# A change to a kernel

A Trainium2 kernel in raw Bass. Each change is traced through the code before it is run; then its result is given, and at the end why.

## The inputs

From the reference program:

~~~python
D_MODEL = 1024
BATCH = 1
SEQ = 256
DEPTH = 1
DEC_BATCH = 1
DEC_SEQ = 512
PAST_LEN = 128
N_META = 16
EPS = 1e-6
D_FF = 2816
SSD_D_INNER = D_MODEL
SSD_HEADDIM = 64
SSD_HEADS = SSD_D_INNER // SSD_HEADDIM
SSD_GROUPS = 4
SSD_STATE = 128
SSD_CONV = 5
SSD_CHUNK = 128
SSD_GN = SSD_GROUPS * SSD_STATE
SSD_CONV_DIM = SSD_D_INNER + 2 * SSD_GN
HG_WIDTH = D_MODEL
HG_HEADDIM = 128
HG_HEADS = HG_WIDTH // HG_HEADDIM
HG_CHUNK = 64
IN_WIDTHS = (SSD_D_INNER, SSD_CONV_DIM, 2 * SSD_HEADS, HG_WIDTH, 2 * HG_WIDTH, HG_WIDTH, HG_WIDTH, 2 * D_MODEL)
IN_COLS = sum(IN_WIDTHS)
kernel_name = 'hybrid_ssd_hgrn2_bidir_encoder'
_drawn_inputs = setup_inputs
def setup_inputs(seed: int = 0) -> dict:
    key = jax.random.key(seed)
    ks = jax.random.split(key, 26)
    nrm = lambda k, shape, scale: jax.random.normal(k, shape, jnp.float32) * scale
    gain = lambda k, shape: 1.0 + 0.05 * jax.random.normal(k, shape, jnp.float32)
    dt0 = jnp.exp(jax.random.uniform(ks[0], (DEPTH, 2, SSD_HEADS), jnp.float32, np.log(1e-3), np.log(1e-1)))
    return {
        'x_prompt': nrm(ks[1], (BATCH, SEQ, D_MODEL), 1.0),
        'x_sample': nrm(ks[2], (DEC_BATCH, DEC_SEQ, D_MODEL), 1.0),
        'meta_tokens': nrm(ks[3], (N_META, D_MODEL), 1.0),
        'ffn1_norm': gain(ks[4], (DEPTH, D_MODEL)),
        'ffn1_w_gate_up': nrm(ks[5], (DEPTH, D_MODEL, 2 * D_FF), D_MODEL ** -0.5),
        'ffn1_w_down': nrm(ks[6], (DEPTH, D_FF, D_MODEL), D_FF ** -0.5),
        'mix_norm': gain(ks[7], (DEPTH, D_MODEL)),
        'w_in': nrm(ks[8], (DEPTH, D_MODEL, IN_COLS), D_MODEL ** -0.5),
        'ssd_conv_w': nrm(ks[9], (DEPTH, SSD_CONV, SSD_CONV_DIM), SSD_CONV ** -0.5),
        'ssd_conv_b': nrm(ks[10], (DEPTH, SSD_CONV_DIM), 0.02),
        'ssd_dt_bias': dt0 + jnp.log(-jnp.expm1(-dt0)),
        'ssd_a_log': jnp.log(jax.random.uniform(ks[11], (DEPTH, 2, SSD_HEADS), jnp.float32, 1.0, 16.0)),
        'ssd_d': gain(ks[12], (DEPTH, SSD_HEADS)),
        'ssd_norm': gain(ks[13], (DEPTH, SSD_D_INNER)),
        'ssd_w_proj': nrm(ks[14], (DEPTH, SSD_D_INNER, D_MODEL), SSD_D_INNER ** -0.5),
        'hg_lb_table': nrm(ks[15], (2, DEPTH + 1, HG_WIDTH), 0.1),
        'hg_norm': gain(ks[16], (DEPTH, HG_WIDTH)),
        'hg_w_proj': nrm(ks[17], (DEPTH, HG_WIDTH, D_MODEL), HG_WIDTH ** -0.5),
        'w_out': nrm(ks[18], (DEPTH, D_MODEL, D_MODEL), D_MODEL ** -0.5),
        'ffn2_norm': gain(ks[19], (DEPTH, D_MODEL)),
        'ffn2_w_gate_up': nrm(ks[20], (DEPTH, D_MODEL, 2 * D_FF), D_MODEL ** -0.5),
        'ffn2_w_down': nrm(ks[21], (DEPTH, D_FF, D_MODEL), D_FF ** -0.5),
        'final_norm': gain(ks[22], (D_MODEL,)),
    }
def setup_inputs(seed=0):
    import zlib
    import numpy as np
    out = dict(_drawn_inputs(seed))
    spreads = {}
    factors = {'ssd_conv_b': 3.891,
     'ssd_d': 5.606,
     'hg_lb_table': 8.0,
     'hg_norm': 4.17,
     'ffn2_norm': 3.323}
    for name, (base, spread) in spreads.items():
        noise = np.random.default_rng([zlib.crc32(name.encode()), seed]).standard_normal(out[name].shape)
        drawn = base * np.exp(spread * noise) if base else spread * noise
        out[name] = __import__('jax').numpy.asarray(drawn.astype(out[name].dtype))
    for name, factor in factors.items():
        out[name] = (out[name] * factor).astype(out[name].dtype)
    return out
~~~

## The kernel

This version passes the check below. Parts that the changes do not touch are left out, as marked.

~~~python
from contextlib import ExitStack
import concourse.bass as bass
from concourse import mybir
P = 128
F32 = mybir.dt.float32
F32R = mybir.dt.float32r
I32 = mybir.dt.int32
ALU = mybir.AluOpType
ACT = mybir.ActivationFunctionType
D = 1024
KT = D // P
D_FF = 2816
N_META, N_P, N_S = 16, 256, 512
NT = N_META + N_P + N_S
NX = N_P + N_S
HEADS, GROUPS, HPG, STATE, PD = 16, 4, 4, 128, 64
# ... lines 17 to 22 left out
Z0, X0, B0, C0, DT0 = 0, D, 2 * D, 2 * D + 512, 3 * D
HQ0 = DT0 + 2 * HEADS
HF0, HI0, HG0, GA0 = HQ0 + D, HQ0 + 3 * D, HQ0 + 4 * D, HQ0 + 5 * D
FF_GROUPS = [(0, 8), (8, 7), (15, 7)]
assert FF_GROUPS[-1][0] + FF_GROUPS[-1][1] == D_FF // P
CI = 2 + N_META + N_P + 2 + N_META + N_S + 2
CO = CI - (TAPS - 1)
CO_META = [0, N_META + N_P + 2]
NC = NX // P
CP = N_P // P
CO_CHUNK = [N_META + P * c + (0 if c < CP else 2 + N_META) for c in range(NC)]
META = NC
FFN_JOBS = sum(2 * n + KT for _, n in FF_GROUPS)
J_DT = FFN_JOBS
J_SSD = J_DT + 1
J_PA = J_SSD + 6 * GROUPS
J_HG = J_PA + 2 * KT
J_PB = J_HG + 5 * HH
# ... lines 41 to 46 stand in the diff
    return ((c0, SPLIT), (SPLIT, NT))
class Tally:
    def __init__(self, eng, sem):
        self.eng, self.sem, self.n, self.stride, self.i, self.start = eng, sem, 0, 0, None, 0
    def add(self, ins):
        ins.then_inc(self.sem, 1)
        self.n += 1
    def wait(self, back=0):
        self.eng.wait_ge(self.sem, lin(self.n - back, self.stride, self.i))
    def enter(self, i, stride):
        self.i, self.stride, self.start = i, stride, self.n
    def leave(self, trips):
        assert self.n - self.start == self.stride, (self.n - self.start, self.stride)
        self.n = self.start + self.stride * trips
        self.i, self.stride = None, 0
def build(nc, x_prompt, x_sample, meta_tokens, ffn1_norm, ffn1_w_gate_up, ffn1_w_down, mix_norm, w_in,
          ssd_conv_w, ssd_conv_b, ssd_dt_bias, ssd_a_log, ssd_d, ssd_norm, ssd_w_proj, hg_lb_table,
          hg_norm, hg_w_proj, w_out, ffn2_norm, ffn2_w_gate_up, ffn2_w_down, final_norm, y_prompt, y_sample):
    ctx = ExitStack()
    with ctx:
        def sb(name, shape, dt=F32, where=ctx):
            return where.enter_context(nc.sbuf_tensor(name, shape, dt))
        def sem(name):
            return ctx.enter_context(nc.semaphore(name))
        xh = sb("xh", [P, KT, NT], F32R)
        xl = sb("xl", [P, KT, NT], F32R)
        raw = [sb(f"raw{s}", [P, KT, P]) for s in range(2)]
        whi = [sb(f"whi{s}", [P, KT, P], F32R) for s in range(2)]
        wlo = [sb(f"wlo{s}", [P, KT, P], F32R) for s in range(2)]
# ... lines 76 to 103 left out
        norm_w = {n: vec_b[:, KT * k:KT * (k + 1)] for k, n in enumerate(["ffn1", "mix", "ssd", "hg", "ffn2", "final"])}
# ... lines 105 to 128 left out
        m_a = scope(lambda new: dict(lo=new("ya_lo", [P, KT, NX], F32R), _pad=new("pad_a", [P, KT * N_META]),
                                     hi=new("ya_hi", [P, KT, NX], F32R)))
        m_h = scope(lambda new: dict(
# ... lines 132 to 136 left out
            lo=new("hlo", [P, 2, 2]), nw=new("hnw", [P, 1]), turn=new("turn", [P, NC]),
# ... lines 138 to 140 left out
        m_b = scope(lambda new: dict(lo=new("yb_lo", [P, KT, NX], F32R), _pad=new("pad_b", [P, KT * N_META]),
                                     hi=new("yb_hi", [P, KT, NX], F32R), mh=new("mh", [P, KT, NX], F32R),
# ... lines 143 to 152 left out
        dif, osq = rs, acc[:, 0:NX]
        slot = [ctx.enter_context(nc.psum_tensor(f"slot{s}", [P, 2 * BANK], F32)) for s in range(2)]
        aux2 = [ctx.enter_context(nc.psum_tensor(f"aux{s}", [P, 2 * BANK], F32)) for s in range(2)]
        out_ps = slot + aux2
        aux = [aux2[b // 2][:, BANK * (b % 2):BANK * (b % 2 + 1)] for b in range(4)]
        h_spill = nc.dram_tensor("h_spill", (P, KT, NX), F32, kind="Internal").ap()
        m_spill = nc.dram_tensor("m_spill", (KT, P, NX), F32, kind="Internal").ap()
        vec_in = sem("vec_in")
        const_ok = sem("const_ok")
        vec_mm = sem("vec_mm")
        lb_sub, lb_exp, dec_ok = sem("lb_sub"), sem("lb_exp"), sem("dec_ok")
        vec_ok = sem("vec_ok")
        x_in = [sem(f"x_in{s}") for s in range(2)]
# ... lines 166 to 172 stand in the diff
        sq_ok, acc_ok = sem("sq_ok"), sem("acc_ok")
        norm_mm, rs_ln, rs_ok = sem("norm_mm"), sem("rs_ln"), sem("rs_ok")
        tmp_ok, xh_ok = sem("tmp_ok"), sem("xh_ok")
        xn_ok = [sem("xn_even"), sem("xn_odd")]
        spill_out, spill_in = sem("spill_out"), sem("spill_in")
        dve_step, act_step, pool_step = sem("dve_step"), sem("act_step"), sem("pool_step")
        dt_exp, dt_ok, dt_mm, dt_tok, dt_sum, dt_dec, dt_all = (
            sem(n) for n in ("dt_exp", "dt_ok", "dt_mm", "dt_tok", "dt_sum", "dt_dec", "dt_all"))
        z_ok, conv_ok, co_ok, tr_mm, tr_ok = (sem(n) for n in ("z_ok", "conv_ok", "co_ok", "tr_mm", "tr_ok"))
        gat_ok, xw_ok, up_mm, up_ok = sem("gat_ok"), sem("xw_ok"), sem("up_mm"), sem("up_ok")
        off_mm, off_ok, yoff_ok = sem("off_mm"), sem("off_ok"), sem("yoff_ok")
        rh_ok, rl_ok, seg_mm, exp_ok = sem("rh_ok"), sem("rl_ok"), sem("seg_mm"), sem("exp_ok")
        cb_mm, cbm_ok, wy_ok = sem("cb_mm"), sem("cbm_ok"), sem("wy_ok")
        xdt_ok, y_mm, yz_ok, ya_ok = sem("xdt_ok"), sem("y_mm"), sem("yz_ok"), sem("ya_ok")
        pa_hi, pa_lo = sem("pa_hi"), sem("pa_lo")
        pm_out, m_in = [sem("pm_out0"), sem("pm_out1")], [sem("m_in0"), sem("m_in1")]
        f_ok, ln_ok, bc_ok, d_ok, e_ok, k_ok, q_ok = (sem(n) for n in ("f_ok", "ln_ok", "bc_ok", "d_ok", "e_ok", "k_ok", "q_ok"))
        ht_mm, ht_ok, kv_mm, kv_ok, a_mm, am_ok, o_mm = (
            sem(n) for n in ("ht_mm", "ht_ok", "kv_mm", "kv_ok", "a_mm", "am_ok", "o_mm"))
        osq_ok, os_mm, ors_ln, ors_ok, yb_ok = (sem(n) for n in ("osq_ok", "os_mm", "ors_ln", "ors_ok", "yb_ok"))
        mg_ok, mh_ok, ml_ok = sem("mg_ok"), sem("mh_ok"), sem("ml_ok")
        out_mm, out_ok = sem("out_mm"), [sem("out_ok0"), sem("out_ok1")]
        out_done = [sem("out_done0"), sem("out_done1")]
# ... lines 196 to 200 left out
        def wait(eng, sem_, n, v, G):
            if G[1] is not None or v + n * G[0] > 0:
                eng.wait_ge(sem_, lin(v + n * G[0], n, G[1]))
        H_BANKS = [[(0, -1)], [(1, 3), (1, 11)], [(0, 0), (0, 4), (1, 2), (1, 10)], [(0, 1), (0, 5), (1, 1), (1, 9)],
                   [(0, 2), (0, 6), (1, 8)], [(0, 7), (1, 7)], [(0, 8), (1, 6)], [(0, 9), (1, 5)], [(0, 10)]]
        H_UPD = [v for b in H_BANKS for v in b]
        H_END = [sum(map(len, H_BANKS[:u + 1])) for u in range(len(H_BANKS))]
        X_TILES = [(meta_tokens, 0, N_META, 0)] + [(x_prompt[0], P * c, P, N_META + P * c) for c in range(CP)] + \
            [(x_sample[0], P * c, P, N_META + N_P + P * c) for c in range(NC - CP)]
        FFNS = [(0, f1, 0, ffn1_w_gate_up[0], ffn1_w_down[0]), (J_FF2, f2, N_META, ffn2_w_gate_up[0], ffn2_w_down[0])]
        def ffn_groups(j0):
            out = []
            for n, (f, k) in enumerate(FF_GROUPS):
# ... lines 214 to 225 stand in the diff
            rows = lambda v: v.rearrange("a (t p) -> (a t) p", p=P)
            for k in range(TAPS):
                sp.dma_start(f1["va"][16 * k:16 * (k + 1), :], ssd_conv_w[0, k].rearrange("(t p) -> t p", p=P)).then_inc(vec_in, 16)
            sp.dma_start(f1["va"][80:96, :], rows(ssd_conv_b)).then_inc(vec_in, 16)
            sp.dma_start(f1["va"][96:128, :], hg_lb_table.rearrange("d l (t p) -> (d l t) p", p=P)).then_inc(vec_in, 16)
            for k, v in enumerate((ffn1_norm, mix_norm, ssd_norm, hg_norm, ffn2_norm)):
                sp.dma_start(f1["vb"][KT * k:KT * (k + 1), :], rows(v)).then_inc(vec_in, 16)
            sp.dma_start(f1["vb"][5 * KT:6 * KT, :], final_norm.rearrange("(t p) -> t p", p=P)).then_inc(vec_in, 16)
            sp.dma_start(dtb[:, :], ssd_dt_bias.rearrange("a d h -> (d h) a")).then_inc(vec_in, 16)
            sp.dma_start(alog[:, :], ssd_a_log.rearrange("a d h -> (d h) a")).then_inc(vec_in, 16)
            sp.dma_start(drow[:, :], ssd_d.broadcast_to([P, HEADS])).then_inc(vec_in, 16)
            for n, (src, r, k, _) in enumerate(X_TILES):
                if n >= 2:
                    sp.wait_ge(x_mm, n - 1)
                sp.dma_start(f1["io"][n % 2][0:k, :], src[r:r + k, :]).then_inc(x_in[n % 2], 16)
                if n < 2:
                    load(FFNS[0][3][:, D_FF * n:D_FF * n + P], KT, n)
            def ffn(j0, _m, _c0, w_gu, w_down):
                for n, f, k, jg, jd in ffn_groups(j0):
                    first = 1 if jg == 0 else 0
                    with sp.Fori(first, k) as i:
                        load(w_gu[:, at(i, P, f * P)], KT, jg if jg >= 2 else 2, 2, i if jg >= 2 else i - 1)
                        load(w_gu[:, at(i, P, f * P + D_FF)], KT, jg + 1 if jg >= 2 else 3, 2, i if jg >= 2 else i - 1)
                    with sp.Fori(0, KT // 2) as i:
                        for c in range(2):
                            load(w_down[P * f:P * (f + k), at(i, 2 * P, c * P)], k, jd + c, 2, i)
# ... lines 252 to 265 stand in the diff
                        load(W[:, at(i, 2 * P, off + a * P)], KT, J_HG + 5 * a + c, 10, i)
            with sp.Fori(0, KT // 2) as i:
                for c in range(2):
                    load(W[:, at(i, 2 * P, GA0 + D + c * P)], KT, J_PB + c, 4, i)
                for c in range(2):
                    load(hg_w_proj[0][:, at(i, 2 * P, c * P)], KT, J_PB + 2 + c, 4, i)
            with sp.Fori(0, KT // 2) as i:
                for c in range(2):
                    load(w_out[0][:, at(i, 2 * P, c * P)], KT, J_WO + c, 2, i)
            ffn(*FFNS[1])
            for c in range(NC):
                dst = y_prompt[0] if c < CP else y_sample[0]
                r = P * c if c < CP else P * (c - CP)
                sp.wait_ge(out_ok[c % 2], c // 2 + 1)
                sp.dma_start(dst[r:r + P, :], f2["io"][c % 2][:, :]).then_inc(out_done[c % 2], 16)
            for s in range(2):
                sp.wait_ge(out_done[s], 16 * (NC // 2))
        @block.tensor
# ... lines 284 to 290 stand in the diff
                    for t in range(k):
                        if ready:
                            if q == 0:
                                pe.wait_ge(ready[0], ready[2] + t)
                            if q == len(order) - 1:
                                low = ready[1]
                                if isinstance(low, list):
                                    pe.wait_ge(low[t % 2], (ready[2] - 1) // 2 + t // 2 + 1)
                                else:
                                    pe.wait_ge(low, ready[2] + t)
                        for p, (w, x) in enumerate(products):
                            for u, v in halves(c0):
                                mm = pe.matmul(slot[b][:, PC + u:PC + v], w[b][:, t, :], x[:, t, u + off:v + off],
                                               start=(t == 0 and p == 0 and q == 0),
                                               stop=(t == k - 1 and q == len(order) - 1 and p == len(products) - 1))
                mm.then_inc(dense_done, 1)
# ... lines 307 to 311 left out
            def ffn(j0, m, c0, r, nf):
                for n, f, k, jg, jd in ffn_groups(j0):
                    if n == 0:
                        for c in range(2):
                            job(KT, xh, xl, c0, 0, jg + c, ready=(xh_ok, xn_ok, KT * r + 1), late=(c == 0))
                    with pe.Fori(1 if n == 0 else 0, k) as i:
                        for c in range(2):
                            job(KT, xh, xl, c0, 0, jg + c, 2, i)
                    with pe.Fori(0, KT // 2) as i:
                        for c in range(2):
                            job(k, m["ah"], m["al"], c0, 0, jd + c, 2, i, (a_hi_ok, a_ok, nf + f + 1))
# ... lines 323 to 326 left out
            for n, (_, _, k, _) in enumerate(X_TILES):
# ... lines 328 to 338 left out
            job(KT, xh, xl, 0, 0, J_DT, ready=(xh_ok, xn_ok, KT + 1), late=True)
            dtf, daf = m_dt[5], m_dt[6]
            def dt_part():
                pe.wait_ge(rs_ln, 2)
                pe.wait_ge(dt_ok, 2)
                for c in range(NC + 1):
                    k, t = (P, N_META + P * c) if c < NC else (N_META, 0)
                    for q, v in enumerate((dtf, daf)):
# ... lines 347 to 368 left out
            def ssd_states(G):
                wait(pe, yz_ok, 2 * NC, 0, G)
                wait(pe, tr_ok, NC + 2, NC + 2, G)
                for n, (d, c) in enumerate(S_UPD):
                    q, k = (c - META, N_META) if c >= META else (c + 2, P)
                    wait(pe, xw_ok, len(S_UPD), n + 1, G)
                    if n == 8:
                        wait(pe, up_ok, len(S_UPD), 2, G)
                    h = 2 * P * (n % 2)
                    mm = pe.matmul(aux[UP_BANK[n // 2]][:, h:h + 2 * P], m_s["xbt"][0:k, q, 2 * P:3 * P], xws[n][0:k, :],
                                   start=True, stop=True)
                    if n % 2:
                        mm.then_inc(up_mm, 1)
                wait(pe, up_ok, len(S_UPD), len(S_UPD), G)
                wait(pe, co_ok, 4, 4, G)
                wait(pe, tr_ok, NC + 2, NC + 2, G)
                for c in range(NC):
                    t = CO_CHUNK[c]
                    mm = pe.matmul(aux[2 + c // 4][:, P * (c % 4):P * (c % 4 + 1)], m_s["co"][2][:, t:t + P], m_s["co"][3][:, t:t + P],
                                   start=True, stop=True)
                mm.then_inc(cb_mm, 1)
                for c in range(NC):
                    if c >= 2:
                        wait(pe, off_ok, NC, c - 1, G)
                    t = CO_CHUNK[c]
                    for d in range(2):
                        if not (d == 1 and c in (CP - 1, NC - 1)):
                            mm = pe.matmul(aux[c % 2][:, 2 * P * d:2 * P * (d + 1)], m_s["co"][3][:, t:t + P], m_s["prev"][d][:, c, :],
                                           start=True, stop=True)
                    mm.then_inc(off_mm, 1)
            def ssd_step(k, G):
# ... lines 400 to 403 left out
                for u in units:
# ... lines 405 to 409 left out
                    for p, v in enumerate((m_s["rh"], m_s["rl"])):
# ... lines 411 to 423 left out
                                mm = pe.matmul(aux[3][PD * (hh % 2):PD * (hh % 2 + 1), h:h + P], m_s["xdt"][c % 2][d][:, PD * hh:PD * (hh + 1)],
                                               m_s["e"][(2 * c + d) % 4][:, hh, :], start=False, stop=(d == 1), skip_group_check=True)
                if outs:
                    mm.then_inc(y_mm, 1)
            def ssd_job(c, G):
                job(KT, xh, xl, 0 if c < 4 else N_META, 0, J_SSD + 6 * G[0] + c, 6, G[1])
            first = (0, None)
            for c in range(5):
                ssd_job(c, first)
                if c == 2:
                    dt_part()
            pe.wait_ge(dt_all, 1)
# ... lines 436 to 456 stand in the diff
            for k in range(2, 5):
                ssd_step(k, last)
            norm_sum(2, N_META)
            for c in range(2, 4):
                job(KT, m_a["hi"], m_a["lo"], N_META, -N_META, J_PA + c, ready=(pa_hi, pa_lo, 1), late=(c == 2))
            with pe.Fori(1, KT // 2) as i:
                gated(J_PA, m_a["hi"], m_a["lo"], (pa_hi, pa_lo, 1), i)
            def hg_job(j, c, i=None):
                job(KT, xh, xl, 0 if c < 3 else N_META, 0, J_HG + 5 * j + c, 10, i)
            def hg_turn(j, i=None):
                s = j % 2
                pe.wait_ge(k_ok, lin(4 * (j + 1), 8, i))
                pe.wait_ge(ors_ln, lin(j, 2, i))
                pe.wait_ge(yb_ok, lin(j, 2, i))
                for n, (v, blocks) in enumerate(((m_h["v"][s], (0, 1, 2, 3)), (m_h["v"][s], (4, 5, META)),
# ... lines 472 to 475 left out
                    for q, c in enumerate(blocks):
# ... lines 477 to 479 left out
            def hg_states(j, first, last, i=None):
                pe.wait_ge(ht_ok, lin(6 * j + 6, 12, i))
                for u in range(first, last):
                    if u >= 4:
                        pe.wait_ge(kv_ok, lin(len(H_UPD) * j + H_END[u - 4], 2 * len(H_UPD), i))
                    for q, (d, c) in enumerate(H_BANKS[u]):
# ... lines 486 to 536 left out
            with pe.Fori(0, HH // 2 - 1) as i:
# ... lines 538 to 540 left out
            job(KT, xh, xl, N_META, 0, J_PB)
# ... lines 542 to 544 left out
            job(KT, xh, xl, N_META, 0, J_PB + 1)
            hg_sums(HH - 1)
            for c in range(2, 4):
                job(KT, m_b["hi"], m_b["lo"], N_META, -N_META, J_PB + c, ready=(pa_hi, pa_lo, KT + 1), late=(c == 2))
            with pe.Fori(1, KT // 2) as i:
                gated(J_PB, m_b["hi"], m_b["lo"], (pa_hi, pa_lo, KT + 1), i)
            with pe.Fori(0, KT // 2) as i:
                for c in range(2):
                    job(KT, m_b["mh"], m_b["ml"], N_META, -N_META, J_WO + c, 2, i, (mh_ok, ml_ok, 1))
# ... lines 554 to 570 left out
        def _(act):
            own = Tally(act, act_step)
            def split(s, n=0, i=None):
# ... lines 574 to 576 left out
                act.activation(whi[s % 2][:, :, :], raw[s % 2][:, :, :], ACT.Copy).then_inc(w_hi, 1)
# ... lines 578 to 586 left out
            def normed(r, c0):
                for t in range(KT):
                    act.wait_ge(tmp_ok, KT * r + t + 1)
                    act.activation(xh[:, t, c0:], nb[t % 4][:, c0:], ACT.Copy).then_inc(xh_ok, 1)
# ... lines 591 to 593 left out
            def down(m, c0, s, r, last):
                def pair(s, i, end=False):
                    for c in range(2):
                        if not (end and c == 1):
                            split(s + c + 1, 2, i)
                        if last:
                            act.wait_ge(slot_free[(s + c) % 2], lin((s + c) // 2 + 1, 1, i))
                            t = c if i is not None else KT - 2 + c
                            square(m["h"][:, t, c0:] if i is None else m["h"][:, bass.ds(i * 2 + c, 1), c0:],
                                   c, r, c0, t, 2, i)
                if s + KT == JOBS:
                    with act.Fori(0, KT // 2 - 1) as i:
                        pair(s, i)
                    pair(s + KT - 2, None, True)
                else:
                    with act.Fori(0, KT // 2) as i:
                        pair(s, i)
            def ffn(j0, m, c0, r):
                for n, f, k, jg, jd in ffn_groups(j0):
                    with act.Fori(0, k) as i:
# ... lines 614 to 623 left out
            for n, (_, _, k, t) in enumerate(X_TILES):
# ... lines 625 to 651 left out
            def ssd_split(c, G):
                split(J_SSD + 6 * G[0] + c + 1, 6, G[1])
            def ssd_read(c, G):
                s = J_SSD + 6 * G[0] + c
# ... lines 656 to 692 left out
            with act.Fori(0, GROUPS - 1) as g:
                G, N = (0, g), (1, g)
                for k in range(4):
                    ssd_split(k, N)
                    if k:
                        convolved(k - 1, N)
                    ssd_read(k, N)
                    ssd_step(k, G)
                ssd_split(4, N)
                convolved(3, N)
                ssd_turn(N)
                ssd_read(4, N)
                ssd_split(5, N)
                ssd_read(5, N)
            def parts(hi, src, ready):
                act.wait_ge(ready, KT)
                for t in range(KT):
                    act.activation(hi[:, t, :], src[:, t, :], ACT.Copy).then_inc(pa_hi, 1)
            def sigmoid(s, c, i=None):
                read_out(s + c, 4, i, gate[c], ACT.Sigmoid, N_META)
            last = (GROUPS - 1, None)
            split(J_PA + 1)
            ssd_step(0, last)
            ssd_step(1, last)
            split(J_PA + 2)
            ssd_step(2, last)
            ssd_step(3, last)
            act.wait_ge(yz_ok, 2 * NC * GROUPS)
            sigmoid(J_PA, 0)
            sigmoid(J_PA, 1)
            split(J_PA + 3)
            parts(m_a["hi"], m_s["ya"], ya_ok)
            rms(2, N_META)
            split(J_PA + 4)
            with act.Fori(1, KT // 2) as i:
                split(J_PA + 1, 4, i)
                sigmoid(J_PA, 0, i)
                split(J_PA + 2, 4, i)
                sigmoid(J_PA, 1, i)
                split(J_PA + 3, 4, i)
                split(J_PA + 4, 4, i)
# ... lines 734 to 759 left out
            def hg_turn(j, i=None):
                vt, kt = m_h["vt"], m_h["kt"]
                for n, (dst, c, m) in enumerate(((vt, 0, 0), (vt, 4, 1), (kt[0], 0, 0), (kt[0], 4, 1), (kt[1], 0, 0), (kt[1], 4, 0))):
# ... lines 763 to 805 left out
            with act.Fori(0, HH // 2 - 1) as i:
# ... lines 807 to 819 left out
            def merged(c, i):
                act.wait_ge(mg_ok, lin(c + 1, 2, i))
                act.activation(m_b["mh"][:, c:c + 1, :] if i is None else m_b["mh"][:, bass.ds(i * 2 + c, 1), :], prod[c], ACT.Copy).then_inc(mh_ok, 1)
            parts(m_b["hi"], m_h["yb"], yb_ok)
# ... lines 824 to 826 left out
            with act.Fori(1, KT // 2) as i:
# ... lines 828 to 846 left out
        def _(dve):
# ... lines 848 to 858 left out
            def normed(h, w, r, q, c0):
                dve.wait_ge(rs_ok, r + 1)
                def low(t):
                    dve.wait_ge(xh_ok, KT * q + t + 1)
                    dve.tensor_tensor(xl[:, t, c0:], nb[t % 4][:, c0:], xh[:, t, c0:].bitcast(F32), ALU.subtract).then_inc(xn_ok[1], 1)
                for t in range(KT):
# ... lines 865 to 868 left out
                    if t in (2, 4, 6):
                        low(t - 1)
                low(KT - 1)
            def down(m, c0, s, r, last, scale):
                with dve.Fori(0, KT // 2) as i:
# ... lines 874 to 880 left out
            def ffn(j0, m, c0, r, nf):
                for n, f, k, jg, jd in ffn_groups(j0):
                    with dve.Fori(0, k) as i:
# ... lines 884 to 890 left out
                        dve.tensor_tensor(m["al"][:, bass.ds(i, 1), c0:], m["p"][:, c0:], m["ah"][:, bass.ds(i, 1), c0:].bitcast(F32),
                                          ALU.subtract).then_inc(a_ok, 1)
# ... lines 893 to 901 left out
            for q in range(2):
                ins = dve.tensor_tensor(lbs[:, 1 + q], lbt[:, :, q, :], lbs[:, 0], ALU.subtract)
# ... lines 904 to 919 left out
            for n, (_, _, k, t) in enumerate(X_TILES):
# ... lines 921 to 952 left out
            dve.wait_ge(dt_mm, 1)
            both = aux[0][:, 0:64 * NC].rearrange("p (c q h) -> p c q h", q=2, h=2 * HEADS)
            flat = lambda v: v.rearrange("p c d h -> p c (d h)")
            dve.tensor_copy(flat(da_t[:, 0:NC]), both[:, :, 1, :]).then_inc(dt_tok, 1)
            dve.tensor_copy(flat(da_t[0:N_META, NC:NC + 1]), aux[0][0:N_META, 64 * NC + 32:64 * NC + 64]).then_inc(dt_tok, 1)
            dve.tensor_copy(flat(dt_t[:, 0:NC]), both[:, :, 0, :]).then_inc(dt_tok, 1)
            dve.tensor_copy(flat(dt_t[0:N_META, NC:NC + 1]), aux[0][0:N_META, 64 * NC:64 * NC + 32]).then_inc(dt_tok, 1)
            dve.wait_ge(dt_tok, 4)
            one(dve.tensor_copy(da_hi[:, :, :, :], da_t[:, 0:NC]))
            own.add(dve.tensor_tensor(da_lo[:, :, :, :], da_t[:, 0:NC], da_hi[:, :, :, :].bitcast(F32), ALU.subtract))
            dve.wait_ge(dt_dec, 4)
            own.add(dve.tensor_tensor(w_t[0:N_META, META, 0, :], w_t[0:N_META, META, 0, :], dt_t[0:N_META, META, 0, :], ALU.mult))
# ... lines 965 to 970 stand in the diff
            U = len(S_UPD)
            ca, prev = m_s["ca"], m_s["prev"]
            def some(v, step, n, G, off=0):
                a = step * G[0] + off
                return v[..., a:a + n] if G[1] is None else v[..., bass.ds(G[1] * step + a if a else (G[1] + 1) * step - step, n)]
            def conv_vectors(G):
                wait(dve, co_ok, 4, 0, G)
                for c, (step, n, off) in ((0, (2, 2, 0)), (2, (1, 1, 8)), (3, (1, 1, 12))):
                    own.add(dve.tensor_copy(m_s["gw"][:, :, c:c + n], some(cw, step, n, G, off)))
                own.wait()
            def convolve(c, G):
                s = J_SSD + 6 * G[0] + c
# ... lines 983 to 986 left out
                for k in range(1, TAPS):
                    ins = dve.scalar_tensor_tensor(ca[:, :], ci[:, k:k + CO], m_s["gw"][:, k, c:c + 1], ca[:, :], ALU.mult, ALU.add)
                    if k < TAPS - 1:
                        one(ins)
                ins.then_inc(conv_ok, 1)
            def scan_vectors(G):
                wait(dve, rl_ok, 2 * NC, 0, G)
                wait(dve, xw_ok, U, 0, G)
                wait(dve, xdt_ok, 2 * NC, 0, G)
                for dst, src in (("gd", drow), ("gdt", dt_t[:, 0:NC]), ("gcd", cd_t), ("gec", ec_t),
                                 ("gah", da_hi[:, :, :, :].bitcast(F32)), ("gal", da_lo[:, :, :, :].bitcast(F32))):
                    own.add(dve.tensor_copy(m_s[dst][...], some(src, HPG, HPG, G)))
# ... lines 999 to 1005 stand in the diff
                        dst = prev[d][:, 0 if c == META else CP if c > META else c - 1, :]
                        wait(dve, up_mm, U // 2, n // 2 + 1, G)
                        dve.tensor_copy(dst, up).then_inc(up_ok, 1)
                    else:
                        dst = prev[d][:, c + 1 if d == 0 else c - 1, :]
                        wait(dve, up_ok, U, n, G)
# ... lines 1012 to 1017 stand in the diff
                    for d in range(1 + two):
                        ins = dve.tensor_tensor(heads4(prev[d][:, c, :]), heads4(aux[c % 2][:, 2 * P * d:2 * P * (d + 1)]),
                                                wide(m_s["gec"][:, c, d, :]), ALU.mult)
                        if d < two:
                            own.add(ins)
                    ins.then_inc(off_ok, 1)
                wait(dve, off_ok, NC, NC, G)
                for u, v in ((0, CP - 1), (CP, NC - 1)):
                    own.add(dve.tensor_tensor(yoff[:, u:v, :], yoff[:, u:v, :], prev[1][:, u:v, :], ALU.add))
                own.wait()
                one(dve.tensor_tensor(prev[1].rearrange("p c (h q) -> p c h q", h=HPG),
                                      m_s["xbt"][:, 2:NC + 2, 0:2 * P].rearrange("p c (h q) -> p c h q", h=HPG),
                                      m_s["gd"][:, :].unsqueeze(1).unsqueeze(3).broadcast_to([P, NC, HPG, PD]), ALU.mult))
                dve.tensor_tensor(yoff[:, :, :], yoff[:, :, :], prev[1][:, :, :], ALU.add).then_inc(yoff_ok, 1)
                wait(dve, yoff_ok, 1, 1, G)
                wait(dve, cb_mm, 1, 1, G)
                for d in range(2):
                    for u, v in ((0, 4), (4, NC)):
                        dve.tensor_tensor(cbm[:, d, u:v, :], aux[2 + u // 4][:, 0:P * (v - u)].rearrange("p (c t) -> p c t", t=P),
                                          incl[d][:, :].unsqueeze(1).broadcast_to([P, v - u, P]), ALU.mult).then_inc(cbm_ok, 1)
# ... lines 1038 to 1043 left out
            def gates(chunks, G):
                for c in chunks:
                    wait(dve, y_mm, 4, Y_STEP[c], G)
                    for q in range(2):
                        s = J_SSD + 6 * G[0] + 4 + q
# ... lines 1049 to 1066 left out
                    dve.tensor_tensor(acc[:, N_META:], acc[:, N_META:], rs[:, N_META:], ALU.add).then_inc(acc_ok, 1)
                    wait(dve, acc_ok, 2, 9 * 2 + 2 + q, G)
                    ya = some(m_s["ya"].rearrange("p t n -> p n t"), 2, 1, G, q).rearrange("p n t -> p t n")
                    dve.tensor_scalar(ya, ys[q], m_s["gn"][:, q:q + 1], None, ALU.mult).then_inc(ya_ok, 1)
            first, last = (0, None), (GROUPS - 1, None)
            conv_vectors(first)
            scan_vectors(first)
            for c in range(4):
                convolve(c, first)
            ssd_states(first)
            with dve.Fori(0, GROUPS - 1) as g:
                G, N = (0, g), (1, g)
                own.enter(g, 3 + 4 * (TAPS - 1) + 2 + 7 + 6 + 4 + 3)
# ... lines 1080 to 1092 stand in the diff
                gates(S_STEPS[k][1], last)
                masked(k, last)
            weighted(last)
            def low_parts(m, src, base):
                for t in range(KT):
                    dve.wait_ge(pa_hi, base + t + 1)
                    dve.tensor_tensor(m["lo"][:, t, :], src[:, t, :], m["hi"][:, t, :].bitcast(F32), ALU.subtract).then_inc(pa_lo, 1)
            low_parts(m_a, m_s["ya"], 0)
            dve.wait_ge(rs_ok, 3)
            with dve.Fori(0, KT // 2) as i:
                own.enter(i, 2)
                for c in range(2):
                    j = J_PA + 2 + c
# ... lines 1106 to 1122 left out
            def of(j, i):
                return slice(j, j + 1) if i is None else bass.ds(i * 2 + j, 1)
            def hg_gates(j, d, i=None):
# ... lines 1126 to 1128 left out
                own.add(dve.tensor_copy(m_h["lo"][:, d, 0:1], oml[:, d, of(j, i)]))
                own.add(dve.tensor_copy(m_h["lo"][:, d, 1:2], lb[:, d, of(j, i)]))
                own.wait()
                dve.wait_ge(slot_free[jj % 2], lin(jj // 2 + 1, 5, i))
                one(dve.tensor_scalar(f[:, c0:], f[:, c0:], m_h["lo"][:, d, 0:1], m_h["lo"][:, d, 1:2], ALU.mult, ALU.add))
                dve.tensor_scalar(k_[:, c0:], f[:, c0:], -1.0, 1.0, ALU.mult, ALU.add).then_inc(f_ok, 1)
            def hg_sums(j, d, i=None):
# ... lines 1136 to 1147 left out
                dve.tensor_tensor(main(dif), main(b_), main(b_)[:, :, mid:mid + 1].broadcast_to([P, 2 * NC, 64]),
                                  ALU.subtract).then_inc(d_ok, 1)
                if d == 0:
                    own.add(dve.tensor_tensor(f[:, 0:N_META], b_[:, N_META - 1:N_META].broadcast_to([P, N_META]), b_[:, 0:N_META],
                                              ALU.subtract))
                dve.tensor_tensor(main(f), main(b_)[:, :, end:end + 1].broadcast_to([P, 2 * NC, 64]), main(b_),
                                  ALU.subtract).then_inc(d_ok, 1)
# ... lines 1155 to 1166 left out
            def hg_states(j, first, last, i=None):
# ... lines 1168 to 1172 left out
                for u, q, (d, c) in ((u, q, v) for u in range(first, last) for q, v in enumerate(H_BANKS[u])):
# ... lines 1174 to 1197 left out
            def hg_out(j, i=None):
# ... lines 1199 to 1203 left out
                yj = m_h["yb"][:, j, :] if i is None else m_h["yb"][:, bass.ds(i * 2 + j, 1), :]
# ... lines 1205 to 1221 left out
            with dve.Fori(0, HH // 2 - 1) as i:
# ... lines 1223 to 1231 left out
            with dve.Fori(0, KT // 2) as i:
                for c in range(2):
# ... lines 1234 to 1244 left out
                    dve.tensor_tensor(m_b["ml"][:, t, :], prod[c], m_b["mh"][:, t, :].bitcast(F32), ALU.subtract).then_inc(ml_ok, 1)
# ... lines 1246 to 1260 left out
        def _(pool):
            own = Tally(pool, pool_step)
            def low(s, n=0, i=None):
                pool.wait_ge(w_hi, lin(s + 1, n, i))
                pool.tensor_tensor(wlo[s % 2][:, :, :], raw[s % 2][:, :, :], whi[s % 2][:, :, :].bitcast(F32), ALU.subtract).then_inc(w_lo, 1)
# ... lines 1266 to 1270 left out
            sel = lambda out, fill, op, mult, step, base: own.add(pool.affine_select(
                out=out, in_=out, compare_op=op, fill=fill, base=base, pattern=[[step, P]], channel_multiplier=mult))
# ... lines 1273 to 1288 left out
            def lows(s, count):
                with pool.Fori(0, count // 2) as i:
                    low(s, 2, i)
                    low(s + 1, 2, i)
                if count % 2:
                    low(s + count - 1)
            def normed(q, c0):
                for t in range(0, KT, 2):
                    pool.wait_ge(xh_ok, KT * q + t + 1)
                    pool.tensor_tensor(xl[:, t, c0:], nb[t % 4][:, c0:], xh[:, t, c0:].bitcast(F32), ALU.subtract).then_inc(xn_ok[0], 1)
            low(0)
# ... lines 1300 to 1305 left out
            low(J_DT + 1)
            h4 = lambda v: v.rearrange("p (h q) -> p h q", h=HPG)
            def ssd_weighted(G):
                wait(pool, gat_ok, 2, 2, G)
                wait(pool, up_mm, len(S_UPD) // 2, 0, G)
                for n, (d, c) in enumerate(S_UPD):
# ... lines 1312 to 1322 left out
            def steps(k, G):
                for u in S_STEPS[k][0]:
                    c, d = S_UNITS[u]
                    wait(pool, y_mm, 4, Y_STEP[c - 2] if c >= 2 else 0, G)
                    pool.tensor_tensor(h4(m_s["xdt"][c % 2][d][:, :]), h4(m_s["xbt"][:, c + 2, 0:2 * P]),
                                       m_s["gdt"][:, c, d, :].unsqueeze(2).broadcast_to([P, HPG, PD]), ALU.mult).then_inc(xdt_ok, 1)
            def ssd_low(c, G):
                low(J_SSD + 6 * G[0] + c + 1, 6, G[1])
            for c in range(5):
                ssd_low(c, (0, None))
            ssd_weighted((0, None))
            ssd_low(5, (0, None))
            with pool.Fori(0, GROUPS - 1) as g:
# ... lines 1336 to 1348 stand in the diff
                if k == 1:
                    low(J_PA + 1)
                steps(k, last)
            low(J_PA + 2)
            def store_pair(i=None):
                low(J_PA + 3, 4, i)
                low(J_PA + 4, 4, i)
                for c in range(2):
                    j = J_PA + 2 + c
                    pool.wait_ge(slot_free[j % 2], lin(j // 2 + 1, 2, i))
                    dst = m_spill[c:c + 1] if i is None else m_spill[bass.ds(i * 2 + c, 1)]
                    pool.dma_start(dst.rearrange("a p n -> p (a n)"), prod[c]).then_inc(pm_out[c], 16)
            store_pair()
            with pool.Fori(1, KT // 2) as i:
                low(J_PA + 1, 4, i)
                low(J_PA + 2, 4, i)
# ... lines 1365 to 1375 left out
            def hg_step(j, i=None):
                for c in range(4):
                    low(J_HG + 5 * (j + 1) + c + 1, 10, i)
                hg_queries(j + 1, 0, i)
                low(J_HG + 5 * (j + 2), 10, i)
                hg_queries(j + 1, 1, i)
            hg_step(-1)
            with pool.Fori(0, HH // 2 - 1) as i:
# ... lines 1384 to 1386 left out
            with pool.Fori(0, KT // 2) as i:
                low(J_PB + 1, 4, i)
                low(J_PB + 2, 4, i)
# ... lines 1390 to 1393 left out
                low(J_PB + 3, 4, i)
                low(J_PB + 4, 4, i)
# ... lines 1396 to 1400 left out
_INS = ["x_prompt", "x_sample", "meta_tokens", "ffn1_norm", "ffn1_w_gate_up", "ffn1_w_down", "mix_norm", "w_in",
        "ssd_conv_w", "ssd_conv_b", "ssd_dt_bias", "ssd_a_log", "ssd_d", "ssd_norm", "ssd_w_proj", "hg_lb_table",
        "hg_norm", "hg_w_proj", "w_out", "ffn2_norm", "ffn2_w_gate_up", "ffn2_w_down", "final_norm"]
_OUTS = [(1, 256, 1024), (1, 512, 1024)]
def kernel(**inputs):
# ... lines 1406 to 1415 left out
    for n, shape in enumerate(_OUTS):
# ... lines 1417 to 1420 left out
~~~

## The check

Each version is built for the chip and then run in the instruction-level simulator with its race detector on. The run must end, and the outputs must be finite and agree with the reference within bounds. A version can fail by a data race, a semaphore race, a deadlock, NaN or inf, wrong values, a read of memory that it has not written, or a refusal by the build. The simulator fills memory that was never written with NaN and refuses most reads of bytes that still belong to an earlier tile. The race detector takes semaphore waits and drains, with what follows from them, as order. Queue order serves between TensorE's matmuls and transposes, except in the row-tile case below; on another engine it does not order a compute instruction's write after an earlier compute instruction's read, whatever the distance. It also counts as data races, when nothing orders them, two engines on one PSUM bank and 32-partition quadrant, reads included; two matmuls from different row tiles of one tiling mode into one bank and quadrant; and two Pool instructions in which different Q7 cores both read or both write the same 16 partitions, the cores being counted from each operand's start partition. A wait on an engine's compute instruction covers its earlier compute instructions. Most reads of SBUF or PSUM bytes last written under another tensor's name are refused, padding included.

## Change 1, to the kernel above

~~~diff
--- before.py
+++ after.py
@@ -41,6 +41,8 @@
 J_WO = J_PB + 2 * KT
 J_FF2 = J_WO + KT
 JOBS = J_FF2 + FFN_JOBS
+LOD0, LOD1 = J_SSD + 7, J_SSD + 6 * GROUPS
+LODS = LOD1 - LOD0 + 1
 def lin(s, n=0, i=None):
     return s if i is None else i * n + s
 def halves(c0):
@@ -166,7 +168,7 @@
         x_mm = sem("x_mm")
         x_ok = sem("x_ok")
         raw_in = [sem(f"raw_in{s}") for s in range(2)]
-        w_hi, w_lo = sem("w_hi"), sem("w_lo")
+        w_hi, w_lo, w_lod = sem("w_hi"), sem("w_lo"), sem("w_lod")
         dense_done = sem("dense_done")
         slot_free = [sem(f"slot_free{s}") for s in range(2)]
         a_hi_ok, a_ok = sem("a_hi_ok"), sem("a_ok")
@@ -214,12 +216,17 @@
                 out.append((n, f, k, j0, j0 + 2 * k))
                 j0 += 2 * k + KT
             return out
+        def low_ready(eng, s, n=0, i=None):
+            if LOD0 <= s <= LOD1:
+                eng.wait_ge(w_lod, lin(s - LOD0 + 1, n, i))
+            else:
+                eng.wait_ge(w_lo, lin(s + 1 - (LODS if s > LOD1 else 0), n, i))
         block = ctx.enter_context(nc.Block())
         @block.sync
         def _(sp):
             def load(src, k, s, n=0, i=None):
                 if s >= 2:
-                    sp.wait_ge(w_lo, lin(s - 1, n, i))
+                    low_ready(sp, s - 2, n, i)
                 sp.dma_start(raw[s % 2][:, 0:k, :], src.rearrange("(k p) m -> p k m", p=P)).then_inc(raw_in[s % 2], 16)
             def at(i, step, base):
                 return bass.ds(i * step + base if base else (i + 1) * step - step, P)
@@ -252,14 +259,22 @@
             ffn(*FFNS[0])
             W = w_in[0]
             load(W[:, DT0:DT0 + P], KT, J_DT)
-            with sp.Fori(0, GROUPS) as g:
-                for c, (off, step) in enumerate(((X0, 2 * P), (X0 + P, 2 * P), (B0, P), (C0, P), (Z0, 2 * P), (Z0 + P, 2 * P))):
-                    load(W[:, at(g, step, off)], KT, J_SSD + c, 6, g)
-            with sp.Fori(0, KT // 2) as i:
+            S_COLS = ((X0, 2 * P), (X0 + P, 2 * P), (B0, P), (C0, P), (Z0, 2 * P), (Z0 + P, 2 * P))
+            for g in range(2):
+                for c, (off, step) in enumerate(S_COLS):
+                    load(W[:, off + g * step:off + g * step + P], KT, J_SSD + 6 * g + c)
+            with sp.Fori(0, GROUPS - 2) as g:
+                for c, (off, step) in enumerate(S_COLS):
+                    load(W[:, at(g, step, off + 2 * step)], KT, J_SSD + 12 + c, 6, g)
+            for c in range(2):
+                load(W[:, GA0 + c * P:GA0 + (c + 1) * P], KT, J_PA + c)
+            for c in range(2):
+                load(ssd_w_proj[0][:, c * P:(c + 1) * P], KT, J_PA + 2 + c)
+            with sp.Fori(0, KT // 2 - 1) as i:
                 for c in range(2):
-                    load(W[:, at(i, 2 * P, GA0 + c * P)], KT, J_PA + c, 4, i)
+                    load(W[:, at(i, 2 * P, GA0 + (c + 2) * P)], KT, J_PA + 4 + c, 4, i)
                 for c in range(2):
-                    load(ssd_w_proj[0][:, at(i, 2 * P, c * P)], KT, J_PA + 2 + c, 4, i)
+                    load(ssd_w_proj[0][:, at(i, 2 * P, (c + 2) * P)], KT, J_PA + 6 + c, 4, i)
             with sp.Fori(0, HH // 2) as i:
                 for a in range(2):
                     for c, off in enumerate((HF0, HF0 + D, HI0, HQ0, HG0)):
@@ -284,7 +299,7 @@
         def _(pe):
             def job(k, hi, lo, c0, off, s, n=0, i=None, ready=None, late=False):
                 b = s % 2
-                pe.wait_ge(w_lo, lin(s + 1, n, i))
+                low_ready(pe, s, n, i)
                 pe.wait_ge(slot_free[b], lin(s // 2, n // 2, i))
                 order = (((whi, hi), (wlo, hi)), ((whi, lo),)) if late else (((whi, hi), (whi, lo), (wlo, hi)),)
                 for q, products in enumerate(order):
@@ -436,21 +451,23 @@
             ssd_turn(first)
             ssd_job(5, first)
             ssd_states(first)
+            ssd_job(0, (1, None))
             with pe.Fori(0, GROUPS - 1) as g:
                 G, N = (0, g), (1, g)
                 for k in range(5):
-                    ssd_job(k, N)
+                    if k:
+                        ssd_job(k, N)
                     ssd_step(k, G)
                 ssd_turn(N)
                 ssd_job(5, N)
                 ssd_states(N)
+                ssd_job(0, (2, g))
             def gated(s, hi, lo, ready, i):
                 for c in range(2):
-                    job(KT, xh, xl, N_META, 0, s + c, 4, i)
+                    job(KT, xh, xl, N_META, 0, s + 4 + c, 4, i - 1)
                 for c in range(2, 4):
-                    job(KT, hi, lo, N_META, -N_META, s + c, 4, i, ready)
+                    job(KT, hi, lo, N_META, -N_META, s + 4 + c, 4, i - 1, ready)
             last = (GROUPS - 1, None)
-            job(KT, xh, xl, N_META, 0, J_PA)
             ssd_step(0, last)
             ssd_step(1, last)
             job(KT, xh, xl, N_META, 0, J_PA + 1)
@@ -965,6 +982,9 @@
             own.wait()
             dve.tensor_tensor(w_t[:, 0:NC], w_t[:, 0:NC], dt_t[:, 0:NC], ALU.mult).then_inc(dt_all, 1)
             dve.wait_ge(dt_all, 1)
+            def low(s, n, i):
+                dve.wait_ge(w_hi, lin(s + 1, n, i))
+                dve.tensor_tensor(wlo[s % 2][:, :, :], raw[s % 2][:, :, :], whi[s % 2][:, :, :].bitcast(F32), ALU.subtract).then_inc(w_lod, 1)
             def wide(v):
                 return v.unsqueeze(2).broadcast_to([P, HPG, PD])
             heads4 = lambda v: v.rearrange("p (h q) -> p h q", h=HPG)
@@ -999,7 +1019,7 @@
                 dve.tensor_copy(m_s["gw_t"][:, 0:NC, :, :], some(w_t[:, 0:NC], HPG, HPG, G)).then_inc(gat_ok, 1)
                 dve.tensor_copy(m_s["gw_t"][0:N_META, META, 0, :], some(w_t[0:N_META, META, 0, :], HPG, HPG, G)).then_inc(gat_ok, 1)
                 own.wait()
-            def ssd_states(G):
+            def ssd_states(G, s=None):
                 for n, (d, c) in enumerate(S_UPD):
                     up = aux[UP_BANK[n // 2]][:, 2 * P * (n % 2):2 * P * (n % 2 + 1)]
                     if c >= META or (d == 1 and c in (CP - 1, NC - 1)):
@@ -1012,6 +1032,8 @@
                         one(dve.tensor_tensor(heads4(dst), heads4(prev[d][:, c, :]), wide(m_s["gcd"][:, c, d, :]), ALU.mult))
                         wait(dve, up_mm, U // 2, n // 2 + 1, G)
                         dve.tensor_tensor(dst, dst, up, ALU.add).then_inc(up_ok, 1)
+                if s is not None:
+                    low(s, 6, G[1])
                 for c in range(NC):
                     wait(dve, off_mm, NC, c + 1, G)
                     two = c not in (CP - 1, NC - 1)
@@ -1080,13 +1102,15 @@
                 conv_vectors(N)
                 for k in range(4):
                     decays(k, G)
+                    low(J_SSD + 6 + k + 1, 6, g)
                     gates(S_STEPS[k][1], G)
                     convolve(k, N)
                     masked(k, G)
+                low(J_SSD + 6 + 5, 6, g)
                 scan_vectors(N)
                 gates(S_STEPS[4][1], G)
                 weighted(G)
-                ssd_states(N)
+                ssd_states(N, J_SSD + 6 + 6)
                 own.leave(GROUPS - 1)
             for k in range(5):
                 decays(k, last)
@@ -1336,13 +1360,10 @@
                 G, N = (0, g), (1, g)
                 decays(0, G)
                 for k in range(4):
-                    ssd_low(k, N)
                     steps(k, G)
                     if k < 3:
                         decays(k + 1, G)
-                ssd_low(4, N)
                 ssd_weighted(N)
-                ssd_low(5, N)
             last = (GROUPS - 1, None)
             for k in range(4):
                 decays(k, last)
~~~

### Trace

1. Hunks in order.
 - Constants `LOD0`, `LOD1`, `LODS`.
 - A new semaphore `w_lod`.
 - `low_ready`, which picks `w_lod` or `w_lo`. `load` now waits on it for s-2.
 - SP: SSD loads are split into groups 0 and 1 unrolled plus a loop of two; the `J_PA` loads into one unrolled pair of pairs plus a loop of three.
 - PE `job` waits through `low_ready`.
 - PE: job 0 of each next group moves from the loop top to the end of the trip before; `gated` is re-based by 4 with `i - 1`; the separate `J_PA` job is removed.
 - DVE: a new `low` writes `wlo`, reads `raw` and `whi`, and increments `w_lod`.
 - DVE `ssd_states` takes an optional `s`; the loop calls `low` six times per trip.
 - Pool: six `ssd_low` calls per trip are removed.

2. Numbers. `FFN_JOBS` = (16+8)+(14+8)+(14+8) = 68, so J_DT=68, J_SSD=69, J_PA=93, J_HG=109. LOD0=76, LOD1=93, LODS=18. The removed calls were `low(J_SSD + 6 + k + 1)` for k=0..5 and g=0..2, which is 76..81, 82..87, 88..93. The new DVE calls are `J_SSD + 6 + k + 1` = 76..79, `J_SSD + 6 + 5` = 80 and `J_SSD + 6 + 6` = 81, each with stride 6. The same 18 jobs are covered, in ascending order on one engine.
 Pool still does 69 by `low(J_DT + 1)`, 70..75 before the loop, then 94 by `low(J_PA + 1)`.

3. Does each `low_ready` stay in one class over its loop, with the right value?
 - SP unrolled: s=69..80 waits on 67..78. 75 gives `w_lo` ≥ 76, and 76..78 give `w_lod` ≥ 1..3.
 - SP loop: s=81+c+6g waits on 79..84, then 85..90. All lie in range, and the first value is 4.
 - `J_PA`: s=93, 94, 95 waits on 91, 92, 93, so `w_lod` ≥ 16, 17, 18. s=96 waits on 94, so `w_lo` ≥ 95-18 = 77, which is Pool's 76 early jobs plus job 94.
 - Later loops begin at 97 and stay above LOD1.
 All agree.

4. Are the columns right? `off + g*step` for X0 gives 1024, then 1280. The loop's `off + 2*step` gives 1536, then 1792. Z0 in the loop is 512+256g, a nonzero base, which `at` handles. For `J_PA`, GA0 tiles 0 and 1 come first, then `(c + 2)*P + 256i`, ending at tile 7 for i=2. `ssd_w_proj` follows the same form. No column is skipped or repeated.

5. PE. `ssd_job(0, (1, None))` is s=75: `w_lo` ≥ 76, slot_free[1] ≥ 37. In the loop k=1..4 are 76..79, with `w_lod` ≥ 1..4 + 6g. Job 5 is 80+6g. `ssd_job(0, (2, g))` is 81+6g with `w_lod` ≥ 6+6g and slot_free 40+3g. The last trip gives s=93 with `w_lod` ≥ 18 and slot_free 46 = 93//2, the old `J_PA` value. PE's order of jobs is unchanged, because the end of one trip meets the start of the next.
 `gated(J_PA)` at i=1 is s=97: 98-18 = 80, which is 76 + jobs 94..97. `gated(J_PB)` shifts by 4 with i-1 and gives its old job numbers.

6. Question: job 93 now runs with c0=0 where it had N_META. Does that spoil anything? It writes 16 more columns of slot 1, which the SSD projection jobs with c=0 and c=2 also write, after the same slot_free wait. Its operands `xh[:, t, 0:]` are those the other SSD jobs read. `sigmoid` passes N_META to `read_out`, and columns of a matmul are independent. Harmless extra work.

7. Operands of DVE `low`: float32 `raw`, bitcast `whi`, F32R `wlo`, all in SBUF from partition 0 with shape [P, KT, P]. VectorE already does such subtractions into F32R tiles. `own` is not touched, so `own.enter`'s stride still holds. The name `low` inside `normed` is local to it.

8. Buffers. `raw[s%2]` and `whi[s%2]` for job s: DVE waits `w_hi` ≥ s+1, which follows ACT's split of s. DVE's read of raw against the DMA for s+2: `load` waits on low(s). DVE's read of `whi` against split(s+2): that split reads raw, so it follows the load, which follows low(s); its own wait lines (574-576) are left out. PE's read of `wlo` from job s-2 against DVE's write: the Pool version had only the `w_hi` wait too, so the order comes through ACT's split, in those left-out lines. That chain names no low engine in what is printed.

9. Deadlock question: DVE now waits on ACT in mid-loop. Trip g=0:
 - `low(76)` needs split(76), ACT's first act of the trip, which needs load 76 (low 74) and at most job 74. Both precede the loop.
 - `low(77)` follows DVE's `decays(1)`. It needs ACT past read of 75 and `ssd_step(0)`. DVE has already issued `decays(0)`, `masked(0)` and `decays(1)`.
 - `low(78)` needs ACT past `convolved(0)`, read of 76 and step 1. Job 76 needs `w_lod` 1, and DVE has done `convolve(1)` and `masked(1)`.
 - `low(79)` needs step 2 and read of 77, behind low(77) and `masked(2)`.
 - `low(80)` stands after `masked(3)` and needs split(80), after read of 78 and step 3.
 The pattern moves forward one job at a time.

10. `low(81)` stands between state updates and the off products. It needs ACT past `convolved(3)`, `ssd_turn(N)` and read of 79. PE has passed step 4 and its turn before that. PE's `ssd_states` needs `xw_ok`, which needs `gat_ok` from `scan_vectors`, already issued on DVE. PE then waits `up_ok` in full, which DVE gives before `low(81)`, and off products wait `off_ok` only from c=2, given right after. ACT's split(81) needs none of the off products. Closed. Trip g=2 ends with split(93), whose load waits `w_lod` ≥ 16 (job 91), the same shape.

11. Removed Pool waits: does Pool lose an order it used? `ssd_weighted(N)` used to follow w_hi ≥ 81+6g. It waits `gat_ok` from DVE, issued after DVE's `low(80)`, which waited that value, so the order is inherited. `steps` keeps its own `y_mm` wait for `xdt`. `decays` of Pool is in left-out lines; in the last group the same `decays` and `steps` run with lows only at k=1, so they carry waits of their own as far as the print shows.

12. Semaphore race: `w_lod` is incremented by DVE alone and `w_lo` by Pool alone, each in order, and neither is cleared.

13. Weighing. Counts, columns, classes and order all close. The riskiest new access is DVE's write of `wlo[s % 2]` in `low`. It is closed for readers by PE's `low_ready` and for its sources by `dve.wait_ge(w_hi, lin(s + 1, n, i))`. Residual doubt lies in unseen ACT and Pool lines. The forecast is a pass.

Verdict before the run: it passes the check (chance of passing: 87 in 100).

### Result

The version passed the check. It also gave the right result on a Trainium2 chip.

## Why change 1 passed

A near version deadlocked:

~~~text
DeadlockException: Deadlock detected!
simulate(): machine quiescent with 8 timeline(s) still parked — deadlock:
  The program has branches, so an instruction said to be still to come may never run.
  Core 0: PE is stuck at I-11169 (FusedRegOps, just before kernel.py:318): w_lod (Sem115) is 18 and must be >= 22. Everything found on this core that adds to it has run; DVE I-9021 (TensorTensor, kernel.py:987) is the last in program order.
[cut]
~~~

From that version to this one:

~~~diff
--- before.py
+++ after.py
@@ -465,7 +465,7 @@
             def gated(s, hi, lo, ready, i):
                 for c in range(2):
-                    job(KT, xh, xl, N_META, 0, s + c, 4, i)
+                    job(KT, xh, xl, N_META, 0, s + 4 + c, 4, i - 1)
                 for c in range(2, 4):
-                    job(KT, hi, lo, N_META, -N_META, s + c, 4, i, ready)
+                    job(KT, hi, lo, N_META, -N_META, s + 4 + c, 4, i - 1, ready)
             last = (GROUPS - 1, None)
             ssd_step(0, last)
~~~

The rule is in the code: `low_ready` tests only the base, `if LOD0 <= s <= LOD1:`, and then adds `n*i` to whichever threshold it chose. A rolled loop is therefore safe only if its base job and every job it reaches lie in the same class.

The easiest place to break was the loop `pe.Fori(1, KT // 2)` over `gated`. With J_PA = 93 = LOD1, the near version's `job(KT, xh, xl, N_META, 0, s + c, 4, i)` passes base 93 at c=0. That selects `w_lod` with 93-76+1 = 18, plus 4 at i=1, which makes 22. The real job is 97, whose low part Pool makes and counts on `w_lo`. DVE counts only jobs 76..93, which is 18.

The message shows exactly this: PE at I-11169, `w_lod` "is 18 and must be >= 22", everything that adds to it having run.

The passing line `s + 4 + c, 4, i - 1` names the same jobs from base 97, outside the range. The wait becomes `w_lo` ≥ 98-18 = 80, which Pool reaches with jobs 0..75 and 94..97. SP keeps the same rule through its split: the `J_PA` loop's bases, less two, start at 95, and the group loop's run from 79 to 84.

The trace in hindsight. The forecast was right. Steps 3 and 5 decided it: step 3 asked whether each `low_ready` stays in one class over its loop, and step 5 computed 98-18 = 80 for job 97. The near version's message shows that class question was the live one. 

Step 8 on reuse of `whi` and `wlo`, step 10 on ACT and PE progress, and step 11 on Pool's `decays` rested partly on left-out lines. The pass settles those doubts in the simulator only; the separate chip run gave the right result.

To carry over. When one semaphore is split in two by job range and a helper picks between them from the base index at build time, check for every rolled loop that the base and all jobs it reaches fall in the same range.
